# A change to a kernel

A Trainium2 kernel in raw Bass. Each change is traced through the code before it is run; then its result is given, and at the end why.

## The inputs

From the reference program:

~~~python
D_MODEL = 1024
BATCH = 1
SEQ = 256
DEPTH = 2
CHUNK = 64
Q_BLOCK = 128
HEAD_DIM = 64
NEG_INF = -1e30
LN_EPS = 1e-5
RMS_EPS = 1e-6
MLA_HEADS = 8
MLA_Q_RANK = 384
MLA_KV_RANK = 256
MLA_NOPE = 64
MLA_ROPE = 32
MLA_V = 64
ROPE_THETA = 10000.0
SWA_HEADS = 8
SWA_KV_HEADS = 2
SWA_WINDOW = 128
SWA_LEFT_CHUNKS = SWA_WINDOW // CHUNK
FOX_HEADS = 8
CK_HEADS = 8
CK_LEFT_CHUNKS = 8
REL_MAX = 256
REL_TABLE = REL_MAX + CHUNK
D_FF = -(-8 * D_MODEL // (3 * 256)) * 256
DEEPNORM_ALPHA = (2 * DEPTH) ** 0.25
DEEPNORM_BETA = (8 * DEPTH) ** -0.25
AB_SPLITS = (MLA_Q_RANK, MLA_KV_RANK, MLA_ROPE, SWA_HEADS * HEAD_DIM, SWA_KV_HEADS * HEAD_DIM, SWA_KV_HEADS * HEAD_DIM)
CD_SPLITS = (FOX_HEADS * HEAD_DIM,) * 3 + (FOX_HEADS,) + (CK_HEADS * HEAD_DIM,) * 3
AB_MIX = MLA_HEADS * MLA_V + SWA_HEADS * HEAD_DIM
CD_MIX = (FOX_HEADS + CK_HEADS) * HEAD_DIM
DEPTH_2 = 1
HEAD_DIM_2 = 128
MOBA_HEADS = 6
MOBA_BLOCK = 256
MOBA_TOPK = 3
MOBA_QCHUNK = 32
GMLP_GROUPS = 6
def setup_inputs(seed=0):
    out = dict(first_inputs(seed))
    for name, value in second_inputs(seed + 1).items():
        if name != "x":
            out[name + "_2"] = value
    return out
def setup_inputs(seed=0):
    import zlib
    import numpy as np
    out = dict(_drawn_inputs(seed))
    spreads = {}
    factors = {'ab_q_norm': 8.0,
     'ab_kv_norm': 8.0,
     'ab_sinks': 8.0,
     'cd_rel_bias': 7.386,
     'mem_norm_g_2': 8.0,
     'gmlp_ln_g_2': 5.837,
     'b_spatial_2': 4.113}
    for name, (base, spread) in spreads.items():
        noise = np.random.default_rng([zlib.crc32(name.encode()), seed]).standard_normal(out[name].shape)
        drawn = base * np.exp(spread * noise) if base else spread * noise
        out[name] = jnp.asarray(drawn.astype(out[name].dtype))
    for name, factor in factors.items():
        out[name] = (out[name] * factor).astype(out[name].dtype)
    return out
~~~

## The kernel

This version passes the check below. Parts that the changes do not touch are left out, as marked.

~~~python
from collections import namedtuple
from contextlib import ExitStack
import numpy as np
import concourse.bass as bass
from concourse import mybir
F32 = mybir.dt.float32
F32R = mybir.dt.float32r
ACT = mybir.ActivationFunctionType
ALU = mybir.AluOpType
P = 128
TT = 2
S = TT * P
# ... lines 13 to 19 left out
SWA_H, SWA_KV, HD = 8, 2, 64
FOX_H = CK_H = 8
AB_W = Q_RANK + KV_RANK + MLA_ROPE + SWA_H * HD + 2 * SWA_KV * HD
CD_W = 3 * FOX_H * HD + FOX_H + 3 * CK_H * HD
CD_V = FOX_H + (FOX_H + CK_H) * HD
# ... lines 25 to 29 left out
AW, BW, CW = MOBA_H * HD2, 6 * 128, XA_H * HD2
# ... lines 31 to 52 left out
GEMMS = {**PRODUCTS, **{name: Gemm(name, 8, 1, width, 1, 0, 0) for name, width in ROWS.items()}}
# ... lines 54 to 60 left out
    plan, at = {}, 0
# ... lines 62 to 90 left out
def pair_block(pair, n):
    return FOX_H + (3 * pair + n) * 2 * HD
def runs(blocks, lo, hi):
    pieces = []
    for at, width, array, column in blocks:
        first, last = max(at, lo), min(at + width, hi)
        if first < last:
            pieces.append((first - lo, last - first, array, column + first - at))
    return pieces
VALUES = [(0, FOX_H, "cd_in", 0)] + [(FOX_H + 2 * HD * p, 2 * HD, "cd_in", pair_block(p, 2))
# ... lines 101 to 130 left out
def ahead(c):
    m = 0
    while m < CHUNKS and FREED_BY[m] < c:
        m += 1
    return min(m, c + 1 + LEAD)
PAIRS = 16
STREAMS = {"moba": (0, 6), "xa": (6, 10)}
L0_PLACES = ([("ab_in", 10), ("ab_in", 11)] + [("uq", n) for n in range(3)] + [("ukv", n) for n in range(2)]
             + [("mem_k", n) for n in range(4)] + [("mem_v", n) for n in range(4)] + [("ab_out", n) for n in range(4)])
L1_PLACES = ([("cd_v", n) for n in range(12)] + [("cd_qk", n) for n in range(16)]
             + [("cd_out", n) for n in range(4)])
STAGES = {p: [L0_PLACES[m] for m in places] for p, places in enumerate([
# ... lines 143 to 150 stand in the diff
    order = L0_PLACES if place in L0_PLACES else L1_PLACES
    at = order.index(place)
    return at_stage(order[at - 1], stage) if at else []
LAST_SUMS = {STAGES[PAIRS // 2 - 1][3]: "up0", STAGES[PAIRS - 1][3]: "up1"}
MEM_K, MEM_V, TAB = 0, 1024, 2048
PROJ0, Q0, K0, V0, O0 = 5120, 8000, 9536, 11072, 12096
PROJ1, O1, CUM = 5120, 11280, 13328
A2, B2 = 2048, 8192
EXTRA = 5120
ARENA = 14144
def view(base, offset, dims):
    return bass.AP(tensor=base.tensor, offset=base.offset + offset, ap=[base.ap[0]] + [list(d) for d in dims])
def build_program(nc, d, out):
    with ExitStack() as ctx:
# ... lines 165 to 183 left out
        arena = sb("arena", [P, ARENA])
        extra_hi = nc.alloc_sbuf_tensor_at("extra_hi", [P, NS, SLOT], F32R, offset=arena_at + 4 * EXTRA)
        extra_lo = nc.alloc_sbuf_tensor_at("extra_lo", [P, NS, SLOT], F32R, offset=arena_at + 4 * (EXTRA + NS * SLOT))
        ident = sb("ident", [P, P])
# ... lines 188 to 190 left out
        pair_probs = sb("pair_probs", [P, 4, 384])
        probs = pair_probs[:, :, :].rearrange("p e n -> p (e n)")[:, 0:1024].rearrange("p (b n) -> p b n", b=2)
        pair_st = sb("pair_st", [P, 2, 5, 4])
        probs_t = sb("probs_t", [P, 2, 512])
# ... lines 195 to 207 left out
        psum = ctx.enter_context(nc.psum_tensor("psum", [P, 8, 512], F32))
# ... lines 209 to 212 left out
        QK_BANK, LOGIT_BANK, PT_BANK, O_BANK = 4, 5, 6, 7
# ... lines 214 to 238 left out
        pair_turned, pair_copied, pair_logits = sem("pair_turned"), sem("pair_copied"), sem("pair_logits")
        pair_max, pair_exp, pair_scaled = sem("pair_max"), sem("pair_exp"), sem("pair_scaled")
        probs_turned, probs_copied, pair_summed = sem("probs_turned"), sem("probs_copied"), sem("pair_summed")
        o_hi, o_lo = sem("o_hi"), sem("o_lo")
# ... lines 243 to 251 left out
        f_abs, f_ln, log_f_ready, cum_ready, cum_copied = (sem("f_abs"), sem("f_ln"), sem("log_f_ready"),
                                                           sem("cum_ready"), sem("cum_copied"))
# ... lines 254 to 260 left out
        loads = ["x0", "x1", "x_right", "mem_g", "mem", "gains", "rope", "swa", "masks", "heads", "ln0", "ln1", "ln2",
                 "ln3",
                 "rel", "cum", "norm_g", "gmlp_g", "final_g", "wsp", "bsp"]
        loaded = {n: sem(f"loaded_{n}") for n in loads}
        def cols(at, width):
            return arena[:, at:at + width]
        def region(at, width):
            return arena[:, at:at + TT * width].rearrange("p (t n) -> p t n", t=TT)
        mem_x, o0 = region(O0, D), region(O0, D)
        mem_k, mem_v = arena[:, MEM_K:MEM_K + XA_H * S].rearrange("p (h n) -> p h n", h=XA_H), region(MEM_V, CW)
        proj0, q0, proj1, o1 = region(PROJ0, AB_W), region(Q0, MLA_H * MLA_D), region(PROJ1, CD_V), region(O1, D)
        k0 = arena[:, K0:K0 + TT * MLA_H * MLA_D].rearrange("p (t h n) -> p t h n", t=TT, h=MLA_H)
# ... lines 273 to 278 stand in the diff
        a2 = region(A2, 3 * AW)
        gate_at = lambda at, heads: arena[:, at:at + heads * S].rearrange("p (h n) -> p h n", h=heads)
        gates_a, q_c, gates_c = gate_at(A2 + 6 * AW, MOBA_H), gate_at(A2, XA_H), gate_at(A2 + XA_H * S, XA_H)
        root_row = arena[:, 13568:13568 + S]
        root_cells, root_turn = [arena[:, at:at + TT * 32].rearrange("p (t n) -> p t n", t=TT) for at in (13824, 13888)]
        b2 = region(B2, 3 * BW)
        a2_out = lambda t: arena[:, A2 + t * D:A2 + (t + 1) * D]
        y2 = region(A2 + 2 * D, D)
        sig = ln_par
        def hidden_count(layer, j):
            return layer * BY_HIDDEN + j - BY_TOKEN + 1
        def hidden_banks(u):
# ... lines 291 to 294 left out
        h_tile = probs[:, :, :].rearrange("p b (t n) -> p b t n", t=TT)
        SWA_AT = Q_RANK + KV_RANK + MLA_ROPE
        SWA_GROUP = (2 + SWA_H // SWA_KV) * HD
        VALUES_AT = FOX_H
        Head = namedtuple("Head", "dim scale q k v mask full out gate sink")
        def head_of(h):
            cut = lambda m, at, w: (lambda t: m[:, t, at:at + w])
            if h < 8:
                at = SWA_AT + h // 4 * SWA_GROUP
                return Head(HD, HD ** -0.5, cut(proj0, at + (2 + h % 4) * HD, HD), cut(proj0, at, HD),
                            cut(proj0, at + HD, HD), table[:, h, :], False,
                            cut(o0, h * HD, HD), None, h)
            if h < 16:
                h -= 8
                return Head(MLA_D, MLA_D ** -0.5, cut(q0, h * MLA_D, MLA_D), lambda t: k0[:, t, h, :],
                            lambda t: v0[:, t, h, :], masks[:, 0, :], False, cut(o0, SWA_H * HD + h * MLA_V, MLA_V),
                            None, None)
            if h < 32:
                h -= 16
                mask = fox_table[:, h, :] if h < FOX_H else table[:, h - FOX_H, :]
                return Head(HD, HD ** -0.5, None, None, cut(proj1, VALUES_AT + h * HD, HD), mask, False,
                            cut(o1, h * HD, HD), None, None)
            if h < 38:
                h -= 32
                return Head(HD2, HD2 ** -0.5, cut(a2, h * HD2, HD2), cut(a2, AW + h * HD2, HD2),
                            cut(a2, 2 * AW + h * HD2, HD2), masks[:, 1, :], False, None, gates_a[:, h, :], None)
            h -= 38
            return Head(HD2, HD2 ** -0.5, q_c[:, h, :], mem_k[:, h, :], cut(mem_v, h * HD2, HD2),
                        None, True, None, gates_c[:, h, :], None)
        def gated_at(h):
            return h if h < MOBA_H else 12 + h - MOBA_H
        BLOCKS = {"mem_k": (0, mem_k), "in_ga": (2, gates_a), "in_c": (5, q_c)}
        def block_sums(name, j):
            base, dst = BLOCKS[name]
            u = PRODUCTS[name].u0 + j
            both = psum[:, 2 * (u % 2):2 * (u % 2) + 2, :]
            if name == "in_c" and j >= 2:
                dst, at = gates_c, 2 * (j - 2)
            else:
                at = 2 * j
            return base + j + 1, u, dst[:, at:at + 2, :], both[:, :, 0:S], both[:, :, S:2 * S]
        def gates_made(h):
            return h // 2 + 1
        def to_turn(h):
            hd = head_of(h)
            if 8 <= h < 16 or h >= 32:
                return [hd.q(0), hd.q(1), hd.k(0), hd.k(1)]
# ... lines 342 to 347 stand in the diff
            s = W_SLOT[c]
            return base_hi[:, s, at:at + n] if s < NS else extra_hi[:, s - NS, at:at + n]
        def w_lo(c, at, n):
            s = W_SLOT[c]
            return base_lo[:, s, at:at + n] if s < NS else extra_lo[:, s - NS, at:at + n]
        def stage_of(c, w):
            s = STAGE[c]
            return stage[:, s, 0:w] if s < NS else late_stage[s // 2 % 2][:, s % 2, 0:w]
        def pair_sums(j):
            u = PRODUCTS["cd_qk"].u0 + j
            both = psum[:, 2 * (u % 2):2 * (u % 2) + 2, :]
            return u, qk_t[:, j % 2, :].rearrange("p (b n) -> p b n", b=2), both[:, :, 0:S], both[:, :, S:2 * S]
# ... lines 360 to 365 left out
        def _(sp):
# ... lines 367 to 377 left out
            def columns(array, k0, count, column, width):
                pitch = ROWS[array]
                return bass.AP(tensor=d["w_" + array].tensor, offset=k0 * P * pitch + column,
                               ap=[[pitch, P], [P * pitch, count], [1, width]])
            def load_chunk(g, n):
# ... lines 383 to 386 left out
                for at, width, array, column in pieces:
                    sp.dma_start(stage_of(c, WIDTH[c]).rearrange("p (k n) -> p k n", k=g.kp)[:, :, at:at + width],
                                 columns(array, n * g.kp % g.kc, g.kp, column, width)).then_inc(staged[STAGE[c]], 16)
# ... lines 390 to 405 left out
            for n, (t, lo, hi) in enumerate(((0, 0, 512), (0, 512, 1024), (1, 0, 256), (1, 256, 512))):
                sp.wait_ge(rms_done, 9 + n)
                sp.dma_start(out[t * P:(t + 1) * P, lo:hi], a2_out(t)[:, lo:hi]).then_inc(stored, 16)
            sp.wait_ge(stored, 16 * 5)
        @block.gpsimd
        def _(pool):
            def load(name, dst, src):
                pool.dma_start(dst, src).then_inc(loaded[name], 16)
            pool.memset(ident[:, :], 1.0).then_inc(ident_set, 1)
            for n, step in enumerate((-1, 1)):
                pool.wait_ge(ident_set, n + 1)
                pool.affine_select(out=ident[:, :], in_=ident[:, :], compare_op=ALU.is_ge, fill=0.0, base=0,
# ... lines 418 to 433 left out
            pool.wait_ge(pair_summed, PAIRS // 2)
            pool.wait_ge(hi_done, PRODUCTS["up0"].c0 + 16)
            rel = d["rel"]
            for h in range(0, CK_H, 2):
                if h:
                    pool.wait_ge(pool_step, h)
                for at, keys in ((0, P), (P, S)):
                    load("rel", probs_t[:, :, at:at + keys],
                         bass.AP(tensor=rel.tensor, offset=h * REL_PITCH, ap=[[1, P], [REL_PITCH, 2], [1, keys]]))
                pool.wait_ge(loaded["rel"], 16 * (h + 2))
                for at, keys in ((0, P), (P, S)):
                    pool.tensor_scalar(table[:, h:h + 2, at:at + keys],
                                       view(probs_t[:, 0, 0:1], at + keys - 1, [[512, 2], [-1, keys]]),
                                       HD ** 0.5, None, ALU.mult).then_inc(pool_step, 1)
# ... lines 448 to 450 left out
            def spread_decay():
                pool.wait_ge(cum_copied, 1)
# ... lines 453 to 473 left out
            pool.wait_ge(pair_summed, PAIRS)
# ... lines 475 to 484 left out
        def _(pe):
# ... lines 486 to 488 left out
            def turn_part(part, name, src, ready):
# ... lines 490 to 494 left out
                for k in range(w):
                    last = pe.transpose(turn_bank(name, g)[:, k * P:(k + 1) * P], src(k0 + k, t), ident[:, :])
                last.then_inc(turned, 1)
            def step(g, j, hi, lo, k0=0, turned_by=None, between=None):
# ... lines 499 to 502 left out
                for m in range(cps):
                    n = j * cps + m
                    c = g.c0 + n
                    for kk in range(g.kp):
                        k = m * g.kp + kk
                        wh, wl = w_hi(c, kk * g.n, g.n), w_lo(c, kk * g.n, g.n)
                        for t in range(TT):
                            turn_of = turned_by is not None and j == 0 and turned_at(turned_by, t, k)
                            acc = psum[:, 2 * pair + t, 0:g.n]
                            ah, al = hi[:, k0 + k, t * P:(t + 1) * P], lo[:, k0 + k, t * P:(t + 1) * P]
# ... lines 513 to 524 left out
            def gemm(name, hi, lo, k0=0, turned_by=None, between=None, first=0):
                g = PRODUCTS[name]
                for j in range(first, g.steps):
                    step(g, j, hi, lo, k0, turned_by, between)
# ... lines 529 to 585 left out
            def wide(name, hi, lo, turned_by, k0=0, between=None, head=0, second=None, first_turn=None,
# ... lines 587 to 595 left out
                def products(k, t, halves, passes=range(3)):
# ... lines 597 to 604 left out
                    ah, al = hi[:, k0 + k, t * P:(t + 1) * P], lo[:, k0 + k, t * P:(t + 1) * P]
                    for a, w in [((ah, w_hi), (ah, w_lo), (al, w_hi))[m] for m in passes]:
# ... lines 607 to 613 left out
                        for half in halves:
                            quarter = name == "out" and (t, half) == (1, 1)
                            summed = k == (head - 1 if quarter else g.kc - 1) and a is al
                            last = pe.matmul(psum[:, 2 * ((g.u0 + half) % 2) + t, :], a, w(c, half * 512, 512),
                                             start=(k == 0 and w is w_hi and a is ah), stop=summed)
                            if summed and (t, half) != (1, 1):
# ... lines 620 to 637 left out
                for first, end in spans:
# ... lines 639 to 656 left out
                    for t in range(TT):
# ... lines 658 to 668 left out
                        def last_quarter():
                            for piece, bank in enumerate((PT_BANK, O_BANK)):
                                for k in range(first, end):
                                    c = g.c0 + k
                                    ah, al = hi[:, k, P:S], lo[:, k, P:S]
# ... lines 674 to 746 left out
            def up(layer):
# ... lines 748 to 750 left out
                def turn_step(j):
# ... lines 752 to 754 left out
                    for k in range(2):
                        for t in range(TT):
                            last = pe.transpose(turn_bank(name, g0 + j)[:, (k * TT + t) * P:(k * TT + t + 1) * P],
                                                h_tile[:, j % 2, t, k * P:(k + 1) * P], ident[:, :])
# ... lines 759 to 812 left out
            def slot(stream, s):
                lo_h, hi_h = STREAMS[stream]
                h = lo_h + s
                if stream == "moba" and h < hi_h:
                    if h >= 1:
                        pe.wait_ge(qk_copied, h)
                    for n, src in enumerate(to_turn(2 * PAIRS + h)):
                        last = pe.transpose(psum[0:src.shape[-1], QK_BANK, n * P:(n + 1) * P], src, ident[:, :])
                    last.then_inc(qk_turned, 1)
                h = lo_h + s - 3
                if lo_h <= h < hi_h:
                    hd = head_of(2 * PAIRS + h)
# ... lines 825 to 827 left out
                    for kt in range(TT):
                        first = 0 if hd.full else kt * P
                        last = pe.matmul(psum[:, O_BANK, first:S], hd.v(kt),
                                         probs_t[:, h % 2, kt * S:kt * S + S - first], start=(kt == 0), stop=(kt == 1))
                    last.then_inc(pv_ready, 1)
                h = lo_h + s - 2
                if lo_h <= h < hi_h:
                    hd = head_of(2 * PAIRS + h)
# ... lines 836 to 838 left out
                    n0 = keys0(hd)
                    pairs = ([(0, 0), (0, 1), (1, 0), (1, 1)] if hd.full else [(0, 0), (0, 1), (1, 1)])
                    for n, (kt, t) in enumerate(pairs):
                        at = t * n0 + kt * P
                        last = pe.transpose(psum[:, PT_BANK, n * P:(n + 1) * P], probs[:, h % 2, at:at + P],
                                            ident[:, :])
                    last.then_inc(p_turned, 1)
                h = lo_h + s - 1
                if lo_h <= h < hi_h:
                    hd = head_of(2 * PAIRS + h)
# ... lines 849 to 851 left out
                    else:
                        q, k = hd.q, hd.k
                    if h >= 1:
                        pe.wait_ge(max_ready, h)
                    n0 = keys0(hd)
                    for t in range(TT):
                        nk = S if t else n0
                        last = pe.matmul(psum[:, LOGIT_BANK, t * n0:t * n0 + nk], q[:, t * P:(t + 1) * P], k[:, 0:nk],
                                         start=True, stop=True)
                    last.then_inc(logits_ready, 1)
            issued = {"turned": 0, "logits": 0, "probs": 0, "summed": 0}
            def turn_pair(p):
# ... lines 864 to 872 left out
                if p >= 4:
                    pe.wait_ge(o_lo, issued["summed"])
                    for e, bank in enumerate((QK_BANK, O_BANK)):
                        for n, src in enumerate(to_turn(2 * p + e)):
                            last = pe.transpose(psum[0:MLA_D, bank, n * P:(n + 1) * P], src, ident[:, :])
                else:
                    for n, src in enumerate(to_turn(2 * p)):
                        last = pe.transpose(psum[:, QK_BANK, n * P:(n + 1) * P], src, ident[:, :])
                last.then_inc(pair_turned, 1)
                issued["turned"] += 1
            def multiply_pair(p):
                if p < 8:
                    pe.wait_ge(pair_copied, p + 1)
# ... lines 886 to 927 stand in the diff
                    sum_pair(p)
                for p in at_stage((name, n), 2):
                    turn_probs(p)
                for p in at_stage((name, n), 1):
                    multiply_pair(p)
                for p in at_stage((name, n), 0):
                    if p < 8:
                        turn_pair(p)
            def attending(name, *numbers):
                return {n: lambda n=n: attend(name, n) for n in numbers}
            def slots(stream, *numbers):
                return lambda: [slot(stream, s) for s in numbers]
            tile_of = lambda m, at=0: (lambda k, t: m[:, t, at + k * P:at + (k + 1) * P])
            def ones_by_ones(times):
                for _ in range(times):
                    pe.matmul(psum[:, O_BANK, 0:P], qk_t[:, 0, 0:P], qk_t[:, 0, 0:P], start=True, stop=True)
            pe.wait_ge(ones_set, 1)
            def turn_first():
                turn_x = tile_of(x)
                pe.wait_ge(loaded["x0"], 16)
                for k in range(2):
                    last = pe.transpose(psum[:, PT_BANK, k * P:(k + 1) * P], turn_x(k, 0), ident[:, :])
                last.then_inc(early_turned, 1)
                for k in range(2, 4):
                    last = pe.transpose(turn_bank("x0", 0)[:, k * P:(k + 1) * P], turn_x(k, 0), ident[:, :])
# ... lines 953 to 981 left out
            wide("ab_out", xt_hi, xt_lo, None, between=attending("ab_out", *range(4)), first_turn=first_part("f0", 0),
                 made=(o_hi, o_lo, 0))
            up(0)
            wide("down0", ht_hi, ht_lo, "h0", first_turn=first_part("x1", 1))
            def cumulate():
                pe.wait_ge(log_f_ready, 1)
                pe.wait_ge(loaded["cum"], 16)
                for t in range(TT):
                    last = pe.matmul(psum[0:FOX_H, O_BANK, 0:S], log_f[:, 3, t, :], cum_tri[:, t, :],
# ... lines 991 to 995 left out
            wide("cd_out", ht_hi, ht_lo, None, between=attending("cd_out", *range(4)), first_turn=first_part("f1", 2),
                 made=(o_hi, o_lo, 8))
# ... lines 998 to 1034 left out
            turn_y = [lambda q=q, part=part: turn_part(part, "y", tile_of(y2), [(y_ready, 5 + q)])
                      for q, part in enumerate(turn_parts("y", range(TT)))]
# ... lines 1037 to 1040 left out
        def _(act):
            done = {"chunks": 0, "steps": 0, "due": 0}
            def settle(ins):
                done["steps"] += 1
                ins.then_inc(act_step, 1)
                act.wait_ge(act_step, done["steps"])
            def split_hi(c):
# ... lines 1048 to 1051 left out
                act.copy(w_hi(c, 0, w), stage_of(c, w)).then_inc(hi_done, 1)
# ... lines 1053 to 1076 left out
            def turn(name, hi, k0=0, tiles=range(TT)):
                for part in turn_parts(name, tiles):
                    turn_part(part, name, hi, k0)
            def turn_part(part, name, hi=xt_hi, k0=0):
                g, t, k, w = part
                act.wait_ge(turned, g + 1)
                act.copy(hi[:, k0 + k:k0 + k + w, t * P:(t + 1) * P],
# ... lines 1084 to 1092 left out
            def turn_hidden(layer, j):
                name, dst = f"h{layer}", ht_hi[:, 2 * j:2 * j + 2, :]
                g = TURNS[name][1] + j
                if j >= BY_TOKEN:
                    act.wait_ge(hidden_made, hidden_count(layer, j))
                    act.copy(dst, h_tile[:, j % 2, :, :]).then_inc(hidden_hi, 1)
                    return
                act.wait_ge(turned, g + 1)
                act.copy(dst, turn_bank(name, g).rearrange("p (k n) -> p k n", k=2)).then_inc(turn_hi, 1)
# ... lines 1102 to 1108 left out
            def slot(stream, s):
                lo_h, hi_h = STREAMS[stream]
                h = lo_h + s - 4
                if lo_h <= h < hi_h:
                    act.wait_ge(head_done, h + 1)
                    act.copy(ht_hi[:, gated_at(h), :], head_of(2 * PAIRS + h).gate).then_inc(gated_hi, 1)
                h = lo_h + s
                if stream == "moba" and h < hi_h:
# ... lines 1117 to 1119 left out
                    act.copy(qk_t[:, h % 2, :], psum[:, QK_BANK, :]).then_inc(qk_copied, 1)
                h = lo_h + s - 2
                if lo_h <= h < hi_h:
                    hd = head_of(2 * PAIRS + h)
                    w = 4 * P if hd.full else 3 * P
# ... lines 1125 to 1127 left out
                    act.copy(probs_t[:, h % 2, 0:w], psum[:, PT_BANK, 0:w]).then_inc(p_copied, 1)
                split_to(done["due"])
                h = lo_h + s - 1
                if lo_h <= h < hi_h:
                    hd = head_of(2 * PAIRS + h)
                    n0, b = keys0(hd), h % 4
                    act.wait_ge(max_ready, h + 1)
                    for t in range(TT):
                        p = probs[:, h % 2, t * n0:t * n0 + (S if t else n0)]
                        last = act.activation(p, p, ACT.Exp, bias=soft[:, b, 1, t:t + 1],
                                              scale=root(t) if hd.full else 1.0, accum_out=soft[:, b, 2, t:t + 1])
                    last.then_inc(exp_ready, 1)
            def copy_block_lows(name, j):
                count, u, dst, highs, lows = block_sums(name, j)
                act.wait_ge(chunk_used, PRODUCTS[name].c0 + 2 * j + 2)
                act.copy(dst, lows).then_inc(block_lows, 1)
            def make_gates(name, j, count):
                dst = block_sums(name, j)[2]
                act.wait_ge(gate_scaled, count)
                act.activation(dst, dst, ACT.Silu).then_inc(gate_ready, 1)
            def exp_pair(p):
                b = p % 2
                act.wait_ge(pair_max, p + 1)
                for e in range(2):
                    at = slice(2 * e, 2 * e + 2)
                    if p < 4:
# ... lines 1154 to 1172 stand in the diff
                for p in at_stage((name, n), 3):
                    split_out(p)
                for p in at_stage((name, n), 2):
                    copy_probs(p)
                if behind_copies:
                    behind_copies()
                split_to(done["due"])
                for p in at_stage((name, n), 1):
                    exp_pair(p)
            def attending(name, *numbers):
                return {n: lambda n=n: attend(name, n) for n in numbers}
            def slots(stream, *numbers):
# ... lines 1185 to 1203 left out
            def copy_to(dst):
                return lambda j, t, acc: act.copy(*dst(j, t, acc))
            def up(layer):
# ... lines 1207 to 1209 left out
                for j in range(g.steps):
# ... lines 1211 to 1214 left out
                    if j >= BY_TOKEN:
                        gates, ups = hidden_banks(g.u0 + j)
                        act.wait_ge(chunk_used, g.c0 + (j + 1) * cps)
                        act.copy(u_tile[:, j % 2, :, :], gates[:, :, S:2 * S]).then_inc(lows_copied, 1)
                        act.copy(h_tile[:, j % 2, :, :], ups[:, :, S:2 * S]).then_inc(lows_copied, 1)
# ... lines 1220 to 1232 left out
            def split_half(c, m, made):
                act.wait_ge(staged[STAGE[c]], 16 * STAGE_USE[c])
                act.copy(w_hi(c, m * FIRST, FIRST), stage_of(c, WIDTH[c])[:, m * FIRST:(m + 1) * FIRST]
                         ).then_inc(made, 1)
            act.wait_ge(early_turned, 1)
            act.copy(xt_hi[:, 0:2, 0:P], psum[:, PT_BANK, 0:2 * P].rearrange("p (k n) -> p k n", k=2)
                     ).then_inc(early_hi, 1)
            act.wait_ge(turned, 1)
            act.copy(xt_hi[:, 2:4, 0:P], turn_bank("x0", 0)[:, 2 * P:4 * P].rearrange("p (k n) -> p k n", k=2)
# ... lines 1242 to 1251 left out
            def memory_norm():
                act.wait_ge(constants_set, 3)
                rms(0, lambda t: mem_x[:, t, :], arena[:, Q0:Q0 + D], D, [(loaded["mem"], 16)])
            def low_rank_norms():
                rms(1, lambda t: proj0[:, t, 0:Q_RANK], arena[:, K0:K0 + Q_RANK], Q_RANK, [read("ab_in", 2)])
                rms(2, lambda t: proj0[:, t, Q_RANK:Q_RANK + KV_RANK], arena[:, K0:K0 + KV_RANK], KV_RANK, [])
# ... lines 1258 to 1268 left out
            def split_kv(j, t, acc):
                kv = acc.rearrange("p (h n) -> p h n", h=4)
                settle(act.copy(k0[:, t, 4 * j:4 * j + 4, 0:MLA_NOPE], kv[:, :, 0:MLA_NOPE]))
                return act.copy(v0[:, t, 4 * j:4 * j + 4, :], kv[:, :, MLA_NOPE:])
# ... lines 1273 to 1287 left out
            def copy_lows(j):
                u, dst, highs, lows = pair_sums(j)
                act.wait_ge(chunk_used, PRODUCTS["cd_qk"].c0 + 2 * j + 2)
                act.wait_ge(pair_logits, max(8, 8 + j - 1))
                act.copy(dst, lows).then_inc(pair_lows, 1)
# ... lines 1293 to 1309 left out
            h_junk = pair_probs[:, :, :].rearrange("p e n -> p (e n)")[:, 0:D]
# ... lines 1311 to 1313 left out
            def columns_from(first):
                def evacuate(j, t, acc):
                    lo = first + j * 512
                    cuts = [lo, *[m for m in (3 * AW, 3 * AW + 2 * BW) if lo < m < lo + 512], lo + 512]
                    for at, end in zip(cuts, cuts[1:]):
                        dst = a2[:, t, at:end] if at < 3 * AW else b2[:, t, at - 3 * AW:end - 3 * AW]
                        last = act.activation(dst, acc[:, at - lo:end - lo],
                                              ACT.Silu if at >= 3 * AW + 2 * BW else ACT.Copy, scale=root(t))
                        if end < lo + 512:
# ... lines 1323 to 1366 left out
            def square(t, n, ready, at, width):
                act.wait_ge(x_ready, ready)
                act.activation(arena[:, B2 + at:B2 + at + width], x[:, t, at:at + width], ACT.Square,
# ... lines 1370 to 1389 left out
        def _(dve):
            done = {"chunks": 0, "steps": 0, "due": 0}
            def settle(ins):
                done["steps"] += 1
                ins.then_inc(dve_step, 1)
                dve.wait_ge(dve_step, done["steps"])
            def split_lo(c):
                w = WIDTH[c]
                dve.wait_ge(hi_done, c + 1)
                dve.tensor_tensor(w_lo(c, 0, w), stage_of(c, w), w_hi(c, 0, w).bitcast(F32), ALU.subtract
# ... lines 1400 to 1420 left out
            def turn(name, hi, lo, k0=0, tiles=range(TT)):
                for part in turn_parts(name, tiles):
                    turn_part(part, hi, lo, k0, name)
            def turn_part(part, hi, lo, k0, name):
                g, t, k, w = part
                dst = (slice(None), slice(k0 + k, k0 + k + w), slice(t * P, (t + 1) * P))
                dve.wait_ge(turn_hi, g + 1)
                if name == "x2":
                    for n in range(w):
                        dst = (slice(None), k + n, slice(t * P, (t + 1) * P))
                        last = dve.scalar_tensor_tensor(lo[dst], turn_bank(name, g)[:, n * P:(n + 1) * P],
                                                        norm_g[:, k + n:k + n + 1], hi[dst].bitcast(F32),
                                                        ALU.mult, ALU.subtract)
                    last.then_inc(turn_lo, 1)
                    return
                dve.tensor_tensor(lo[dst], turn_bank(name, g)[:, 0:w * P].rearrange("p (k n) -> p k n", k=w),
                                  hi[dst].bitcast(F32), ALU.subtract).then_inc(turn_lo, 1)
            def turn_hidden(layer, j):
                name, at = f"h{layer}", slice(2 * j, 2 * j + 2)
                g = TURNS[name][1] + j
                if j >= BY_TOKEN:
                    dve.wait_ge(hidden_hi, hidden_count(layer, j))
                    dve.tensor_tensor(ht_lo[:, at, :], h_tile[:, j % 2, :, :], ht_hi[:, at, :].bitcast(F32),
                                      ALU.subtract).then_inc(hidden_lo, 1)
                    return
                dve.wait_ge(turn_hi, g + 1)
                dve.tensor_tensor(ht_lo[:, at, :], turn_bank(name, g).rearrange("p (k n) -> p k n", k=2),
                                  ht_hi[:, at, :].bitcast(F32), ALU.subtract).then_inc(turn_lo, 1)
# ... lines 1449 to 1464 left out
            def slot(stream, s):
                lo_h, hi_h = STREAMS[stream]
                h = lo_h + s - 4
                if lo_h <= h < hi_h:
                    dve.wait_ge(gated_hi, h + 1)
                    at = gated_at(h)
                    dve.tensor_tensor(ht_lo[:, at, :], head_of(2 * PAIRS + h).gate, ht_hi[:, at, :].bitcast(F32),
                                      ALU.subtract).then_inc(gated_lo, 1)
                h = lo_h + s - 3
                if lo_h <= h < hi_h:
                    hd = head_of(2 * PAIRS + h)
                    dve.wait_ge(gate_ready, gates_made(h))
                    dve.wait_ge(pv_ready, h + 1)
                    dve.tensor_tensor(hd.gate, psum[:, O_BANK, 0:S], hd.gate, ALU.mult).then_inc(head_done, 1)
# ... lines 1479 to 1481 left out
                hd = head_of(2 * PAIRS + h)
                n0, b = keys0(hd), h % 4
# ... lines 1484 to 1486 left out
                for t in range(TT):
                    at, nk = t * n0, S if t else n0
                    added = no_mask[:, 0:nk] if hd.mask is None else hd.mask[:, at:at + nk]
                    last = dve.tensor_tensor_reduce(probs[:, h % 2, at:at + nk], psum[:, LOGIT_BANK, at:at + nk],
                                                    added, hd.scale, -3e38, ALU.add, ALU.max,
                                                    soft[:, b, 0, t:t + 1])
                settle(last)
                if hd.full:
# ... lines 1495 to 1501 left out
                for t in range(TT):
                    part = probs[:, h % 2, t * n0:t * n0 + (S if t else n0)]
                    last = dve.tensor_scalar(part, part, soft[:, b, 4, t:t + 1], None, ALU.mult)
                last.then_inc(head_scaled, 1)
            def add_block_lows(name, j):
                count, u, dst, highs, lows = block_sums(name, j)
                dve.wait_ge(block_lows, count)
                dve.tensor_tensor(dst, dst, highs, ALU.add).then_inc(acc_free[u % 2], TT)
            def scale_gates(name, j):
                add_block_lows(name, j)
                count, u, dst, highs, lows = block_sums(name, j)
                dve.wait_ge(acc_free[u % 2], TT * (u // 2 + 1))
                dve.wait_ge(root_spread, 16)
                dve.tensor_tensor(dst, dst, view(root_row, 0, [[0, 2], [1, S]]), ALU.mult).then_inc(gate_scaled, 1)
            def copy_pair(p):
                dve.wait_ge(pair_turned, p + 1)
                if p:
                    dve.wait_ge(pair_logits, p)
                if p >= 4:
                    dve.tensor_copy(qk_t[0:MLA_D, 0, :], psum[0:MLA_D, QK_BANK, :])
                    last = dve.tensor_copy(qk_t[0:MLA_D, 1, :], psum[0:MLA_D, O_BANK, :])
                else:
                    last = dve.tensor_copy(qk_t[:, p % 2, :], psum[:, QK_BANK, :])
                last.then_inc(pair_copied, 1)
            def mask_pair(p):
                b = p % 2
                if p == 8 or p == 10:
                    dve.wait_ge(fox_masked, 2 if p == 8 else 4)
# ... lines 1530 to 1543 stand in the diff
                if p < 4:
                    for e in range(2):
                        at = slice(2 * e, 2 * e + 2)
                        last = dve.tensor_scalar(pair_st[:, b, 1, at], pair_st[:, b, 0, at],
                                                 head_par[:, 0, 2 * p + e:2 * p + e + 1], -1.0, ALU.max, ALU.mult)
                else:
                    last = dve.tensor_scalar(pair_st[:, b, 1, :], pair_st[:, b, 0, :], -1.0, None, ALU.mult)
                last.then_inc(pair_max, 1)
            def scale_pair(p):
                b = p % 2
                dve.wait_ge(pair_exp, p + 1)
                if p < 4:
                    settle(dve.tensor_tensor(pair_st[:, b, 2, :], pair_st[:, b, 2, :], pair_st[:, b, 3, :], ALU.add))
# ... lines 1557 to 1569 stand in the diff
                for p in at_stage((name, n), 3):
                    rest_out(p)
                for p in at_stage((name, n), 1):
                    mask_pair(p)
                for p in at_stage((name, n), 0):
                    if p < 8:
                        copy_pair(p)
                if behind_copies:
                    behind_copies()
                for p in one_past((name, n), 1):
                    scale_pair(p)
            def attending(name, *numbers):
# ... lines 1582 to 1584 left out
            def rms(k, src, dst, gain, tiles=range(TT)):
                for t in tiles:
                    dve.wait_ge(rms_sd, TT * k + t + 1)
                    settle(dve.reciprocal(rms_st[:, k, 2, t:t + 1], rms_st[:, k, 1, t:t + 1]))
                    dve.scalar_tensor_tensor(dst(t), src(t), rms_st[:, k, 2, t:t + 1], gain, ALU.mult, ALU.mult
# ... lines 1590 to 1595 left out
            def deviate(k, t, m, gain, first=True):
# ... lines 1597 to 1600 left out
                settle(dve.scalar_tensor_tensor(m, m, ln_st[:, k, 24 + 2 * t:25 + 2 * t], gain,
                                                ALU.subtract, ALU.mult))
# ... lines 1603 to 1610 left out
            def norm_tile(k, t):
                dve.wait_ge(loaded[f"ln{k}"], 16)
                r = ln_st[:, k, 30 + t:31 + t]
                for j in range(2):
                    part = x[:, t, j * 512:(j + 1) * 512]
                    settle(dve.scalar_tensor_tensor(part, part, ln_st[:, k, 24 + 2 * t:25 + 2 * t],
                                                    ln_par[:, 0, j * 512:(j + 1) * 512], ALU.subtract, ALU.mult))
# ... lines 1618 to 1637 left out
            def rotate(a, b, cos, sin, tmp):
# ... lines 1639 to 1642 left out
                settle(dve.tensor_tensor(a, tmp(0), tmp(1), ALU.subtract))
                settle(dve.tensor_tensor(b, tmp(2), tmp(3), ALU.add))
            def angles(n, heads):
                return view(rope[:, n, :, :], 0, [[16, TT], [0, heads], [1, 16]])
# ... lines 1647 to 1684 left out
            def split_half(c, m, ready, made):
                hi, full = half(c, m)
                dve.wait_ge(*ready)
                dve.tensor_tensor(w_lo(c, m * FIRST, FIRST), full, hi.bitcast(F32), ALU.subtract).then_inc(made, 1)
            def rest_of(ks, bank, ready, made):
                at = slice(ks[0], ks[-1] + 1)
                dve.wait_ge(ready, 1)
                dve.tensor_tensor(xt_lo[:, at, 0:P], bank.rearrange("p (k n) -> p k n", k=len(ks)),
                                  xt_hi[:, at, 0:P].bitcast(F32), ALU.subtract).then_inc(made, 1)
            rest_of((0, 1), psum[:, PT_BANK, 0:2 * P], early_hi, early_lo)
            hi, full = half(0, 0)
            dve.wait_ge(staged[STAGE[0]], 16)
            dve.tensor_copy(hi, full).then_inc(first_hi, 1)
# ... lines 1698 to 1711 left out
            def copy_key(g):
                dve.wait_ge(*read("ab_in", 2 + g))
                at = SWA_AT + g * SWA_GROUP
                dve.tensor_copy(twice_k[:, :, g, :].rearrange("p t (a n) -> p t a n", a=2),
                                view(proj0[:, 0, at:at + HD], 0, [[AB_W, TT], [0, 2], [1, HD]])
# ... lines 1717 to 1726 left out
            def mla_keys():
                dve.wait_ge(loaded["rope"], 16)
                tmp = lambda n: arena[:, K0 + 512 + n * 64:K0 + 512 + n * 64 + TT * 16].rearrange(
# ... lines 1730 to 1732 left out
                settle(dve.tensor_copy(k0[:, :, :, MLA_NOPE:],
                                       view(proj0[:, 0, Q_RANK + KV_RANK:SWA_AT], 0,
# ... lines 1735 to 1765 left out
            def forget_abs():
                dve.wait_ge(*read("cd_v", 1))
                f = proj1[:, :, 0:FOX_H]
                bias = view(head_par[:, 1, :], 0, [[0, TT], [1, 8]])
# ... lines 1770 to 1772 left out
            def forget_log():
                dve.wait_ge(f_ln, 1)
                dve.scalar_tensor_tensor(log_f[:, 3, :, :], log_f[:, 0, :, :], 0.0, log_f[:, 1, :, :],
                                         ALU.min, ALU.subtract).then_inc(log_f_ready, 1)
            def copy_cumulated():
                dve.wait_ge(cum_ready, 1)
                dve.tensor_copy(cum_k[0:FOX_H, :], psum[0:FOX_H, O_BANK, 0:S]).then_inc(cum_copied, 1)
            def add_lows(j):
                u, dst, highs, lows = pair_sums(j)
                dve.wait_ge(pair_lows, j + 1)
                dve.tensor_tensor(dst, dst, highs, ALU.add).then_inc(acc_free[u % 2], TT)
# ... lines 1784 to 1810 left out
            settle(dve.tensor_copy(root_cells, view(rms_st[:, 3, 2, :], 0, [[1, TT], [0, 32]])))
# ... lines 1812 to 1884 left out
            def final_add(t, at, width, acc):
                part = x[:, t, at:at + width]
# ... lines 1887 to 1896 left out
            def scaled(t, lo, hi):
                cut = slice(lo, hi)
# ... lines 1899 to 1920 left out
            final_add(1, 768, 256, psum[:, O_BANK, 0:256])
# ... lines 1922 to 1932 left out
def shape_constants():
# ... lines 1934 to 1940 left out
    swa = np.stack([tiles(np.where(window < 0, MASKED, -s * np.abs(q - k) * HD ** 0.5)) for s in slopes], 1)
    def angles(theta, width):
        inv = np.float32(theta) ** (-np.arange(0, width, 2, dtype=np.float32) / np.float32(width))
        a = (np.arange(S, dtype=np.float32)[:, None] * inv[None, :].astype(np.float32)).astype(np.float64)
        return [f(a).reshape(TT, P, width // 2).transpose(1, 0, 2) for f in (np.cos, np.sin)]
    c = {"ident": np.eye(P), "masks": np.stack([tiles(by_chunk), tiles(causal)], 1), "swa": swa,
         "rope": np.stack(angles(10000.0, MLA_ROPE) + angles(500000.0, 2 * ROT2), 1),
         "cum": np.where(q <= k, -HD ** 0.5, 0.0).reshape(TT, P, S).transpose(1, 0, 2),
         "sel": np.repeat(np.eye(FOX_H), P, 1)}
    return {n: np.ascontiguousarray(a, dtype=np.float32) for n, a in c.items()}
def kernel(**inputs):
# ... lines 1952 to 1962 left out
    n = FOX_H * HD
    def by_head(w):
        return w.reshape(D, 3, 4, 2 * HD).transpose(0, 2, 1, 3).reshape(D, 3 * 8 * HD)
# ... lines 1966 to 1969 left out
    weights = {"ab_in": ab, "mem_k": a["w_mem_kv_2"][0][:, :CW], "uq": a["ab_w_uq"][0],
               "ukv": a["ab_w_ukv"][0], "mem_v": a["w_mem_kv_2"][0][:, CW:],
               "ab_out": np.roll(a["ab_w_out"][0], SWA_H * HD, 0),
# ... lines 1973 to 1995 left out
~~~

## The check

Each version is built for the chip and then run in the instruction-level simulator with its race detector on. The run must end, and the outputs must be finite and agree with the reference within bounds. A version can fail by a data race, a semaphore race, a deadlock, NaN or inf, wrong values, a read of memory that it has not written, or a refusal by the build. The simulator fills memory that was never written with NaN and refuses most reads of bytes that still belong to an earlier tile. The race detector takes semaphore waits and drains, with what follows from them, as order. Queue order serves between TensorE's matmuls and transposes, except in the row-tile case below; on another engine it does not order a compute instruction's write after an earlier compute instruction's read, whatever the distance. It also counts as data races, when nothing orders them, two engines on one PSUM bank and 32-partition quadrant, reads included; two matmuls from different row tiles of one tiling mode into one bank and quadrant; and two Pool instructions in which different Q7 cores both read or both write the same 16 partitions, the cores being counted from each operand's start partition. A wait on an engine's compute instruction covers its earlier compute instructions. Most reads of SBUF or PSUM bytes last written under another tensor's name are refused, padding included.

## Change 1, to the kernel above

~~~diff
--- before.py
+++ after.py
@@ -143,8 +143,15 @@
     (0, 1, 4, 5), (2, 3, 6, 7), (4, 5, 8, 9), (6, 7, 10, 11), (8, 9, 12, 13), (10, 11, 14, 15), (12, 13, 16, 17),
     (14, 15, 17, 18)])}
 STAGES.update({8 + p: [L1_PLACES[m] for m in places] for p, places in enumerate([
-    (13, 14, 17, 18), (15, 16, 19, 20), (17, 18, 21, 22), (19, 20, 23, 24), (21, 22, 25, 26), (23, 24, 27, 28),
+    (13, 14, 17, 20), (15, 18, 21, 24), (17, 18, 21, 24), (19, 22, 25, 28), (21, 22, 25, 28), (23, 26, 29, 30),
     (25, 26, 29, 30), (27, 28, 30, 31)])})
+def first_of_two(p):
+    return 8 < p < PAIRS - 1 and p % 2 == 1
+def second_of_two(p):
+    return 8 < p < PAIRS - 1 and p % 2 == 0
+def by_two(ins, signal, p):
+    if not first_of_two(p):
+        ins.then_inc(signal, 2 if second_of_two(p) else 1)
 def at_stage(place, stage):
     return [p for p in range(PAIRS) if STAGES[p][stage] == place]
 def one_past(place, stage):
@@ -273,6 +280,8 @@
         v0 = arena[:, V0:V0 + TT * MLA_H * MLA_V].rearrange("p (t h n) -> p t h n", t=TT, h=MLA_H)
         gains = cols(V0, Q_RANK + KV_RANK)
         table = arena[:, TAB:TAB + 8 * 384].rearrange("p (h n) -> p h n", h=8)
+        second_probs_t, last_probs = [arena[:, at:at + 2 * 384].rearrange("p (e n) -> p e n", e=2)
+                                      for at in (O1, O1 + 2 * 384)]
         cum_tri = region(CUM, S)
         cum_k = cols(CUM - S, S)
         twice_k = row_g[:, 0:TT * SWA_KV * 2 * HD].rearrange("p (t g n) -> p t g n", t=TT, g=SWA_KV)
@@ -342,6 +351,16 @@
             both = lambda m: view(m, 0, [[1, 2 * HD]])
             keys = [twice_k[:, t, h // 4, :] if h < 8 else both(hd.k(t)) for t in range(TT)]
             return [both(hd.q(t)) for t in range(TT)] + keys
+        def logit_part(p, e, at, width):
+            if second_of_two(p):
+                return psum[:, (QK_BANK, O_BANK)[e], at:at + width]
+            return psum[:, LOGIT_BANK + e, at:at + width]
+        def probs_of(p, e):
+            return last_probs[:, e, :] if p == PAIRS - 1 else pair_probs[:, 2 * (p % 2) + e, :]
+        def turned_probs(p):
+            return second_probs_t if second_of_two(p) else probs_t[:, :, 0:384]
+        def out_of(p):
+            return psum[:, O_BANK, S:2 * S] if second_of_two(p) else psum[:, O_BANK, 0:S]
         def keys0(hd):
             return S if hd.full else P
         def w_hi(c, at, n):
@@ -886,42 +905,49 @@
                 else:
                     pe.wait_ge(*read("cd_qk", p - 7))
                 if p:
-                    pe.wait_ge(pair_max, p)
+                    pe.wait_ge(pair_max, p - 1 if second_of_two(p) else p)
                 if issued["probs"]:
                     pe.wait_ge(probs_copied, issued["probs"])
+                if second_of_two(p):
+                    pe.wait_ge(cum_copied, 1)
+                    pe.wait_ge(o_lo, issued["summed"])
                 for t in range(TT):
                     nk = S if t else P
                     for e in range(2):
                         rows, b = (slice(0, MLA_D), e) if 4 <= p < 8 else (slice(e * HD, (e + 1) * HD), p % 2)
-                        last = pe.matmul(psum[:, LOGIT_BANK + e, t * P:t * P + nk],
+                        last = pe.matmul(logit_part(p, e, t * P, nk),
                                          qk_t[rows, b, t * P:(t + 1) * P], qk_t[rows, b, S:S + nk],
                                          start=True, stop=True)
-                last.then_inc(pair_logits, 1)
+                by_two(last, pair_logits, p)
                 issued["logits"] += 1
             def turn_probs(p):
                 pe.wait_ge(pair_scaled, p + 1)
+                if second_of_two(p):
+                    pe.wait_ge(o_lo, issued["summed"])
                 pe.wait_ge(pair_max, issued["logits"])
                 if p:
-                    pe.wait_ge(probs_copied, p)
+                    pe.wait_ge(probs_copied, p - 1 if second_of_two(p) else p)
                 for e in range(2):
-                    for n, at in enumerate((0, P, 2 * P)):
-                        last = pe.transpose(psum[:, LOGIT_BANK + e, n * P:(n + 1) * P],
-                                            pair_probs[:, 2 * (p % 2) + e, at:at + P], ident[:, :])
-                last.then_inc(probs_turned, 1)
+                    for at in (0, P, 2 * P):
+                        last = pe.transpose(logit_part(p, e, at, P), probs_of(p, e)[:, at:at + P], ident[:, :])
+                by_two(last, probs_turned, p)
                 issued["probs"] += 1
             def sum_pair(p):
                 pe.wait_ge(probs_copied, p + 1)
                 if p:
-                    pe.wait_ge(o_lo, p)
+                    pe.wait_ge(o_lo, p - 1 if second_of_two(p) else p)
+                if p >= 8:
+                    pe.wait_ge(pair_max, issued["logits"])
+                    pe.wait_ge(probs_copied, issued["probs"])
                 if 4 < issued["turned"] <= 8:
                     pe.wait_ge(pair_copied, issued["turned"])
                 if p >= 8:
                     pe.wait_ge(*read("cd_v", 3))
                 for kt in range(TT):
                     for e in range(2):
-                        last = pe.matmul(psum[e * HD:(e + 1) * HD, O_BANK, kt * P:S], head_of(2 * p + e).v(kt),
-                                         probs_t[:, e, kt * S:S + kt * P], start=(kt == 0), stop=(kt == 1))
-                last.then_inc(pair_summed, 1)
+                        last = pe.matmul(out_of(p)[e * HD:(e + 1) * HD, kt * P:S], head_of(2 * p + e).v(kt),
+                                         turned_probs(p)[:, e, kt * S:S + kt * P], start=(kt == 0), stop=(kt == 1))
+                by_two(last, pair_summed, p)
                 issued["summed"] += 1
             def attend(name, n):
                 for p in at_stage((name, n), 3):
@@ -1154,19 +1180,22 @@
                         act.activation(pair_st[:, b, 3, at], pair_st[:, b, 1, at], ACT.Exp,
                                        bias=head_par[:, 0, 2 * p + e:2 * p + e + 1])
                     for t in range(TT):
-                        part = pair_probs[:, 2 * b + e, t * P:t * P + (S if t else P)]
+                        part = probs_of(p, e)[:, t * P:t * P + (S if t else P)]
                         last = act.activation(part, part, ACT.Exp, bias=pair_st[:, b, 1, 2 * e + t:2 * e + t + 1],
                                               accum_out=pair_st[:, b, 2, 2 * e + t:2 * e + t + 1])
                 last.then_inc(pair_exp, 1)
             def copy_probs(p):
                 act.wait_ge(probs_turned, p + 1)
                 if p:
-                    act.wait_ge(pair_summed, p)
-                act.copy(probs_t[:, :, 0:384], psum[:, LOGIT_BANK:LOGIT_BANK + 2, 0:384]).then_inc(probs_copied, 1)
+                    act.wait_ge(pair_summed, p - 1 if second_of_two(p) else p)
+                both = psum[:, LOGIT_BANK:LOGIT_BANK + 2, 0:384]
+                if second_of_two(p):
+                    both = view(psum[:, QK_BANK, 0:1], 0, [[(O_BANK - QK_BANK) * 512, 2], [1, 384]])
+                act.copy(turned_probs(p), both).then_inc(probs_copied, 1)
             def split_out(p):
                 dst = xt_hi[:, p, :] if p < 8 else ht_hi[:, p - 8, :]
                 act.wait_ge(pair_summed, p + 1)
-                act.copy(dst, psum[:, O_BANK, 0:S]).then_inc(o_hi, 1)
+                act.copy(dst, out_of(p)).then_inc(o_hi, 1)
             def attend(name, n, behind_copies=None):
                 if (name, n) in LAST_SUMS:
                     split_to(min(ahead(PRODUCTS[name].c0 + n + 1), PRODUCTS[LAST_SUMS[name, n]].c0))
@@ -1530,14 +1559,14 @@
                 if p == 12:
                     dve.wait_ge(rel_ready, 2)
                 dve.wait_ge(pair_logits, p + 1)
-                if p >= 2:
+                if 2 <= p < PAIRS - 1:
                     dve.wait_ge(probs_turned, p - 1)
                 for e in range(2):
                     hd = head_of(2 * p + e)
                     for t in range(TT):
                         at, nk = t * P, S if t else P
-                        last = dve.tensor_tensor_reduce(pair_probs[:, 2 * b + e, at:at + nk],
-                                                        psum[:, LOGIT_BANK + e, at:at + nk], hd.mask[:, at:at + nk],
+                        last = dve.tensor_tensor_reduce(probs_of(p, e)[:, at:at + nk],
+                                                        logit_part(p, e, at, nk), hd.mask[:, at:at + nk],
                                                         hd.scale, -3e38, ALU.add, ALU.max,
                                                         pair_st[:, b, 0, 2 * e + t:2 * e + t + 1])
                 settle(last)
@@ -1557,13 +1586,13 @@
                 settle(dve.reciprocal(pair_st[:, b, 4, :], pair_st[:, b, 2, :]))
                 for e in range(2):
                     for t in range(TT):
-                        part = pair_probs[:, 2 * b + e, t * P:t * P + (S if t else P)]
+                        part = probs_of(p, e)[:, t * P:t * P + (S if t else P)]
                         last = dve.tensor_scalar(part, part, pair_st[:, b, 4, 2 * e + t:2 * e + t + 1], None, ALU.mult)
                 last.then_inc(pair_scaled, 1)
             def rest_out(p):
                 hi, lo = (xt_hi[:, p, :], xt_lo[:, p, :]) if p < 8 else (ht_hi[:, p - 8, :], ht_lo[:, p - 8, :])
-                dve.wait_ge(o_hi, p + 1)
-                dve.tensor_tensor(lo, psum[:, O_BANK, 0:S], hi.bitcast(F32), ALU.subtract).then_inc(o_lo, 1)
+                dve.wait_ge(o_hi, p + 2 if first_of_two(p) else p + 1)
+                dve.tensor_tensor(lo, out_of(p), hi.bitcast(F32), ALU.subtract).then_inc(o_lo, 1)
             def attend(name, n, behind_copies=None):
                 if (name, n) in LAST_SUMS:
                     split_to(min(ahead(PRODUCTS[name].c0 + n + 1), PRODUCTS[LAST_SUMS[name, n]].c0))
~~~

### Trace

1. Inventory of the diff.
- STAGES: new places for pairs 8 to 15. Helpers `first_of_two` (9, 11, 13), `second_of_two` (10, 12, 14) and `by_two`.
- `second_probs_t` is arena 11280..12048; `last_probs` is arena 12048..12816.
- `logit_part`: second pairs use banks 4 and 7, others 5 and 6. `probs_of`, `turned_probs` and `out_of` (bank 7, columns 256..512 for second pairs) pick buffers.
- PE multiply/turn/sum: new waits on `cum_copied`, `o_lo`, `pair_max`, `probs_copied`; signals of 0 or 2.
- ACT exp, copy and split_out; DVE mask, scale and rest_out: new operands. `mask_pair(15)` drops its `probs_turned` wait, and `rest_out` of a first pair waits for `p + 2`.

2. Places. L1 indices 0..11 are cd_v, 12..27 cd_qk, 28..31 cd_out. Multiply: p8 at 14, p9+p10 at 18, p11+p12 at 22, p13+p14 at 26, p15 at 28. Turn: 17, 21, 25, 29, and p15 at 30. Sum: 20, 24, 28, 30, and p15 at 31. Every place was in use before. `attend` runs sums, then turns, then multiplies.

3. Do the doubled counts still reach the totals? `pair_logits` goes 8, 9, 11, 13, 15, 16; `probs_turned` and `pair_summed` do the same. The pool's `wait_ge(pair_summed, PAIRS)` is met only by p15. A wait for 10 is met by the jump to 11, one PE increment, with pair 9's work issued earlier on that engine. No foreign increment meets it.

4. Is a qk_t slot overwritten early? `copy_lows(j)` waits `pair_logits >= max(8, 8+j-1)`. j=2 needs 9 (p8 done). j=3 overwrites p9's slot and needs 10, met by 11 after place 18; its chunks end at place 19. j=5 needs 12, has 13 from place 22, and ends at 23. j=7 needs 14, has 15 from place 26, and ends at 27. None needs a multiply behind it on PE.

5. Place 18 by hand. `multiply_pair(9)` waits `pair_max` 9 and `probs_copied` 9, then writes banks 5 and 6 without a signal. `multiply_pair(10)` waits `read("cd_qk", 3)`, `pair_max` 9, `cum_copied` and `o_lo` 8, then writes banks 4 and 7 and adds 2. Row tiles: e=0 goes only to bank 5 or 4, e=1 only to 6 or 7, so two row tiles never share a bank. DVE mask(9) and mask(10) need 10 and 11, hence both matmul sets finished. Slot 1 of pair_probs needs `probs_turned` 8, slot 0 needs 9; both exist by place 17.

6. Place 20: sum(8) writes bank 7 columns 0..256, where pair 10's logits lie. The added `pe.wait_ge(pair_max, issued["logits"])` asks 11, so mask(10) has read them. ACT split_out(8) and DVE rest_out(8) follow one another through `o_hi` 9. The overlap is closed.

7. Place 21: turn(9) waits `pair_scaled` 10, `pair_max` 11, `probs_copied` 9. turn(10) adds `o_lo` 9, so bank 7 has no reader left. ACT copy(9) and copy(10) wait for 10 and 11 with `pair_summed` 9 each. Operand: `view(psum[:, QK_BANK, 0:1], 0, [[1536, 2], [1, 384]])` keeps dim 0 as the partitions and steps inside the 16 KiB row, to banks 4 and 7. The Trainium skill's SBUF page says a later dim steps along the partition; that is what is wanted here.

8. Place 22: multiply(11) waits `pair_max` 11 and `probs_copied` 11; multiply(12) waits `pair_max` 11, `o_lo` 9 and `probs_copied` 11. Banks 4 to 7 are all read out.

9. Place 24: sum(9) waits `pair_max` 13, `probs_copied` 11, `o_lo` 9 and writes bank 7 columns 0..256; sum(10) writes 256..512, waiting `o_lo` 9. Does its start=True spoil pair 9? The PSUM page says `first_mm` clears bits, not data, and pair 9 is complete. ACT reads bank 7 for both, after 11. DVE rest_out(9) waits `o_hi` 11, so ACT's second read has ended; ACT and DVE do not meet in the bank. ht_hi indices are 1 and 2, distinct.

10. Reuse of `second_probs_t`: copy(12) waits `pair_summed` 11, so sum(10) has read it. copy(14) waits 13 likewise. `probs_t`: copy(11) waits 11, copy(13) waits 13, copy(15) waits 15. Slice `kt * S:S + kt * P` ends at 384, the new width.

11. The removed wait. mask(15) at place 28 writes `last_probs`, not pair_probs, so turn(13) is no hazard. The other buffer that wait protected is pair_st[:, 1]. Does scale(15)'s reciprocal write field 4 while scale(13)'s tensor_scalar might still read it? scale(13) is issued at place 27; mask(15) contains `settle(last)`, a DVE wait after it, which covers earlier DVE instructions. Field 1 against exp(13): scale(13) waited `pair_exp` 14. Field 2 is written by ACT after `pair_max` 16, which covers scale(13).

12. The tail. Place 28: sums 11 and 12 wait `pair_max` 15 and `probs_copied` 13; then multiply(15) writes 5 and 6. Place 29: turn(13) waits `pair_max` 16 and `pair_scaled` 14; turn(14) waits `o_lo` 13. scale(15) comes by one_past at 29. Place 30: sum(13) waits `probs_copied` 15; rest_out(13) waits `o_hi` 15, given by split_out(14) at the same place. turn(15) waits `pair_scaled` 16. Place 31: sum(15) waits `o_lo` 15. Each wait is fed by an earlier or the same place.

13. cd_out consumes pair 8+k in `wide` with `made=(o_hi, o_lo, 8)`. Pair 13 is now summed at (cd_out, 2) instead of (cd_out, 0), so product k=5 must come after callback 2; k=3 and 4 need callback 0. The lines placing the callbacks are left out. Keys 0 to 3 beside 8 chunks suggest one per early k, under which k=5 is after all four. The old table already required k=6 after callback 2 and k=7 after callback 3. A placement with k=5 between callbacks 0 and 2 would deadlock; it stays open.

14. Arena bytes. `o1` spans 11280..13328 and the new buffers end at 12816; cum_k starts at 13072, and proj1 ends at 5120 + 2*1032 = 7184. The printed layer 1 lines use nothing else there; outputs go to ht_hi directly. Both buffers are written (ACT copy, DVE mask) before PE reads, under arena. The `extra_*` tensors may overlay this span; LAST_SUMS caps the first split of place 31 at up1's first chunk, after the last reads of these buffers have been issued except their completion, which `pair_summed` 16 or PE progress covers. fox_table and late_stage are unseen. No space is added.

15. Weighing. Nothing printed fails. The riskiest new access is pair 10's logits in bank 7 under sum(8), closed by `pe.wait_ge(pair_max, issued["logits"])`. The remaining doubts are the callback placement inside `wide`, a possible deadlock, and unseen users of arena 11280..12816, a possible race. The forecast is a pass.

Verdict before the run: it passes the check (chance of passing: 80 in 100).

### Result

The version passed the check.

## Why change 1 passed

A near version failed with a data race:

~~~text
PsumBankConflict: PSUM bank conflict (core 0): PE WRITE(psum) and the earlier PE WRITE(psum) both use PSUM bank 4, partitions 0-31, and nothing orders them: the earlier instruction is PE instruction #1896 and engine PE is only synchronized with PE instructions through #1869. PSUM collision: two Tensor Engine matmuls from different row tiles (stationary operands at SBUF partitions 0 and 64, tiling mode 64x128) write the same PSUM bank quadrant (partitions 0-127 and 0-127) without ordering. The PE array runs different row tiles of one tiling mode concurrently; on trn2 this is NRT error 1004 (PSUM_COLLISION) at 4 or more fp32 columns per matmul and silently wrong sums at 1-2 columns.
[cut]
~~~

From that version to this one (the hunks that bear on the fault; 3 others are left out):

~~~diff
--- before.py
+++ after.py
@@ -354,7 +354,5 @@
         def logit_part(p, e, at, width):
             if second_of_two(p):
-                if at == 0:
-                    return psum[:, LOGIT_BANK + e, 3 * P:3 * P + width]
-                return psum[:, QK_BANK, e * S + at - P:e * S + at - P + width]
+                return psum[:, (QK_BANK, O_BANK)[e], at:at + width]
             return psum[:, LOGIT_BANK + e, at:at + width]
         def probs_of(p, e):
@@ -911,4 +909,7 @@
                 if issued["probs"]:
                     pe.wait_ge(probs_copied, issued["probs"])
+                if second_of_two(p):
+                    pe.wait_ge(cum_copied, 1)
+                    pe.wait_ge(o_lo, issued["summed"])
                 for t in range(TT):
                     nk = S if t else P
@@ -934,4 +937,7 @@
                 if p:
                     pe.wait_ge(o_lo, p - 1 if second_of_two(p) else p)
+                if p >= 8:
+                    pe.wait_ge(pair_max, issued["logits"])
+                    pe.wait_ge(probs_copied, issued["probs"])
                 if 4 < issued["turned"] <= 8:
                     pe.wait_ge(pair_copied, issued["turned"])
~~~

The fragile place is `multiply_pair`. For p = 8 to 15, head e uses `qk_t` rows `slice(e * HD, (e + 1) * HD)`, so its stationary operand starts at partition 0 or 64: two row tiles. The deciding rule is in the message and in the PSUM page: different row tiles of one tiling mode may not write one PSUM bank and quadrant together, and queue order does not separate them.

The near version returned `psum[:, QK_BANK, e * S + at - P:e * S + at - P + width]` for a second pair when `at` was not 0, so both heads' t=1 logits went into bank 4. The message names that bank, stationary partitions 0 and 64, and the earlier instruction PE #1896, with PE synchronized only through #1869. It prints no pair number; a second pair's two heads are the likely writers.

Here `psum[:, (QK_BANK, O_BANK)[e], at:at + width]` gives each head a bank of its own, 4 or 7, and first pairs keep 5 and 6. Bank 7 also holds the output sums, so the move needs order: `pe.wait_ge(o_lo, issued["summed"])` before the logits and `pe.wait_ge(pair_max, issued["logits"])` before the sums. At place 20 the latter is a wait for 11, so `mask_pair(10)` has read bank 7 before sum 8 writes it. No run of a version with the two banks but without those waits is shown.

On a chip. No chip run of this version is shown, and a pass in the simulator leaves that open.

The trace in hindsight. The forecast was right. Step 5 decided it: "e=0 goes only to bank 5 or 4, e=1 only to 6 or 7" is exactly what the near version broke, and steps 6 and 9 closed the sharing of bank 7. Step 1 is false in one place: "new places for pairs 8 to 15"; the table changes only pairs 8 to 13, and the rows of 14 and 15 are context lines. The other counts recompute as written. Step 13 rested on left-out callback placement in `wide`, and step 14 on unseen users of the arena span 11280..12816 and the unprinted slot map; the pass settles both for the simulator, with no deadlock and no race reported.

To carry over. When a change gives two half-height matmuls (stationary operands at partitions 0 and 64) new PSUM destinations, check that no bank and quadrant receives both row tiles without a wait between them. If the new bank already serves another product, also find the wait that covers its last reader in each direction.
